# A change to a kernel

A Trainium2 kernel in raw Bass. Each change is traced through the code before it is run; then its result is given, and at the end why.

## The inputs

From the reference program:

~~~python
D_MODEL = 2048
BATCH = 1
SEQ = 256
DEPTH = 1
HEAD_DIM = 128
N_HEAD_SLOTS = 8
DILATED_GROUPS = ((128, 1), (512, 4), (2048, 16))
N_GROUPS = len(DILATED_GROUPS)
ATTN_WIDTH = N_HEAD_SLOTS * HEAD_DIM
POOL_WINDOWS = (2, 4, 8, 16)
N_POOL_GROUPS = len(POOL_WINDOWS)
POOL_WIDTH = D_MODEL // 2
POOL_GROUP = POOL_WIDTH // N_POOL_GROUPS
N_BRANCHES = 2
SPLIT_SIZES = (N_GROUPS * ATTN_WIDTH,
               N_GROUPS * ATTN_WIDTH,
               N_GROUPS * ATTN_WIDTH,
               ATTN_WIDTH,
               POOL_WIDTH,
               POOL_WIDTH,
               N_BRANCHES * D_MODEL)
IN_WIDTH = sum(SPLIT_SIZES)
DEEPNORM_ALPHA = (2.0 * DEPTH) ** 0.25
DEEPNORM_BETA = (8.0 * DEPTH) ** -0.25
LN_EPS = 1e-5
NEG_INF = -1e30
kernel_name = "hybrid_dilated_attn_pool_gated_deepnorm"
_drawn_inputs = setup_inputs
def setup_inputs(seed: int = 0) -> dict:
    key = jax.random.key(seed)
    ks = jax.random.split(key, 11)
    f32 = jnp.float32
    x = jax.random.normal(ks[0], (BATCH, SEQ, D_MODEL), f32)
    w_in = jax.random.normal(ks[1], (DEPTH, D_MODEL, IN_WIDTH), f32) * D_MODEL ** -0.5
    b_gate = jax.random.normal(ks[2], (DEPTH, N_BRANCHES * D_MODEL), f32) * 0.02
    w_pool = jax.random.normal(ks[3], (DEPTH, N_POOL_GROUPS, POOL_GROUP, POOL_GROUP), f32) * POOL_GROUP ** -0.5
    pool_scale = 1.0 + 0.02 * jax.random.normal(ks[4], (DEPTH, POOL_WIDTH), f32)
    w_proj_attn = jax.random.normal(ks[5], (DEPTH, ATTN_WIDTH, D_MODEL), f32) * ATTN_WIDTH ** -0.5 * DEEPNORM_BETA
    w_proj_pool = jax.random.normal(ks[6], (DEPTH, POOL_WIDTH, D_MODEL), f32) * POOL_WIDTH ** -0.5 * DEEPNORM_BETA
    w_out = jax.random.normal(ks[7], (DEPTH, D_MODEL, D_MODEL), f32) * D_MODEL ** -0.5 * DEEPNORM_BETA
    ln_gamma = 1.0 + 0.02 * jax.random.normal(ks[8], (DEPTH, D_MODEL), f32)
    ln_beta = 0.02 * jax.random.normal(ks[9], (DEPTH, D_MODEL), f32)
    return {"x": x, "w_in": w_in, "b_gate": b_gate, "w_pool": w_pool, "pool_scale": pool_scale,
            "w_proj_attn": w_proj_attn, "w_proj_pool": w_proj_pool, "w_out": w_out,
            "ln_gamma": ln_gamma, "ln_beta": ln_beta}
def setup_inputs(seed=0):
    import zlib
    import numpy as np
    out = dict(_drawn_inputs(seed))
    spreads = {}
    factors = {'b_gate': 8.0,
     'pool_scale': 8.0,
     'w_proj_attn': 3.109,
     'ln_gamma': 2.862,
     'ln_beta': 2.783}
    for name, (base, spread) in spreads.items():
        noise = np.random.default_rng([zlib.crc32(name.encode()), seed]).standard_normal(out[name].shape)
        drawn = base * np.exp(spread * noise) if base else spread * noise
        out[name] = __import__('jax').numpy.asarray(drawn.astype(out[name].dtype))
    for name, factor in factors.items():
        out[name] = (out[name] * factor).astype(out[name].dtype)
    return out
~~~

## The kernel

This version passes the check below. Parts that the changes do not touch are left out, as marked.

~~~python
from contextlib import ExitStack
import numpy as np
import concourse.bass as bass
from concourse import mybir
F32 = mybir.dt.float32
F32R = mybir.dt.float32r
ALU = mybir.AluOpType
ACT = mybir.ActivationFunctionType
P = 128
SEQ = 256
D_MODEL = 2048
HEADS = 8
HEAD_DIM = 128
DILATED = ((128, 1), (512, 4), (2048, 16))
GROUPS = len(DILATED)
POOL_WINDOWS = (2, 4, 8, 16)
POOL_GROUP = 256
POOL_WIDTH = D_MODEL // 2
POOL_TILES = POOL_WIDTH // P
POOL_STEPS = 4
POOL_COEFS = POOL_STEPS + 1
LN_EPS = 1e-5
ALPHA = 2.0 ** 0.25
SCALE = HEAD_DIM ** -0.5
NEG_INF = -1e30
TT = SEQ // P
KT = D_MODEL // P
OT = D_MODEL // P
HALF = KT // 2
CHUNK = KT * P
RING = 3
AHEAD = 2
WARM_UP = 8
PIECES = ((0, 2), (2, 4), (4, 8), (8, 12), (12, 16))
A_STEPS, A_CHUNKS = HEADS, 12
B_STEPS, B_CHUNKS = 4, 12
A_BANKED = A_CHUNKS - GROUPS
POOL_MAP = A_STEPS * A_CHUNKS
B_FIRST = POOL_MAP + 1
C_FIRST = B_FIRST + B_STEPS * B_CHUNKS
CHUNKS = C_FIRST + OT
BLOCK = 512
ROWS = 5
BLOCKS = D_MODEL // BLOCK
BLOCK_CHUNKS = OT // BLOCKS
BLOCK_KT = KT // BLOCK_CHUNKS
FROM = 1
V_FIRST, Z_ATTN, U_POOL, Z_POOL = 6, 9, 10, 11
SCORES_AFTER, SOFTMAX_SUM, PT_AFTER, PT_SPLIT = 6, 7, 8, 9
assert V_FIRST % RING == 0 and GROUPS == RING
S0 = GROUPS * P
THIRD = 512 + GROUPS * SEQ
S1 = GROUPS * SEQ
PTW = SEQ + P
PAD = 16
def banked(n, j):
    if n == 0:
        return j - min(max(j - V_FIRST, 0), GROUPS)
    return A_STEPS * A_BANKED + n - B_FIRST + j
def banked_per(n):
    return A_BANKED if n == 0 else B_CHUNKS
def layer_kernel(nc, xt_d, x_d, stream_d, bias_d, scale_d, gamma_d, rows_d, row_kind_d, ident_d, mask_d,
                 coef_d, inv_d, beta_d, out_d):
    with ExitStack() as ctx:
        def sem(name):
            return ctx.enter_context(nc.semaphore(name))
        def psum(name, shape):
            return ctx.enter_context(nc.psum_tensor(name, shape, F32))
        arena = ctx.enter_context(nc.sbuf_tensor("arena", [P, 206 * 256], F32))
        del arena
        base = nc.sbuf_base - 206 * 1024
        base = (base + 31) // 32 * 32
        def place(at, items):
            made = []
            for name, shape, dt in items:
                made.append(nc.alloc_sbuf_tensor_at(name, [P] + shape, dt, offset=at))
                at += 4 * int(np.prod(shape))
            return at, made
        at, (xt, w_raw, w_hi, w_lo, ident, coef, gate_bias, half_bias, pool_scale,
             nmax, smax, den, rden, stats, mv, rstd, shift_parts, shift,
             row_kind) = place(base, [
                 ("xt", [KT, 2, SEQ], F32R),
                 ("w_raw", [RING, CHUNK], F32), ("w_hi", [RING, CHUNK], F32R),
                 ("w_lo", [RING, CHUNK], F32R), ("ident", [P], F32),
                 ("coef", [POOL_TILES * POOL_COEFS], F32), ("gate_bias", [2 * OT], F32),
                 ("half_bias", [2 * OT], F32), ("pool_scale", [POOL_TILES], F32),
                 ("nmax", [8], F32), ("smax", [8], F32), ("den", [8], F32), ("rden", [8], F32),
                 ("stats", [TT, 2 * BLOCKS, 6], F32), ("mv", [TT, 8], F32), ("rstd", [8], F32),
                 ("shift_parts", [TT, 8], F32), ("shift", [8], F32),
                 ("row_kind", [8], F32)])
        at_ya = at
        at, (ya,) = place(at_ya, [("ya", [HEADS, 2, SEQ], F32R)])
        at_p = at
        at, (p_hi, p_lo) = place(at_p, [("p_hi", [POOL_TILES, SEQ], F32R),
                                        ("p_lo", [POOL_TILES, SEQ], F32R)])
        at_szp = at
        at, (szp, corr, gate_f, th_gate, gate, mixed_f, sum_f) = place(at, [
            ("szp", [POOL_TILES, SEQ], F32), ("corr", [2, SEQ], F32), ("gate_f", [2, SEQ], F32),
            ("th_gate", [2, SEQ], F32), ("gate", [2, SEQ], F32), ("mixed_f", [SEQ], F32),
            ("sum_f", [SEQ], F32)])
        at_phase = at
        end_a, (q_hi, q_lo, keys, v_hi, v_lo, mask, s_sb, pt, mixed_corr, silu_za,
                qk_f, u_pad, pool_a, pool_b, inv) = place(at_phase, [
                    ("q_hi", [GROUPS, SEQ], F32R), ("q_lo", [GROUPS, SEQ], F32R),
                    ("keys", [GROUPS, 2, SEQ], F32R),
                    ("v_hi", [TT, GROUPS * P], F32R),
                    ("v_lo", [TT, GROUPS * P], F32R), ("mask", [S0 + S1], F32),
                    ("s_sb", [S0 + S1], F32), ("pt", [GROUPS, 2, PTW], F32R),
                    ("mixed_corr", [SEQ], F32), ("silu_za", [SEQ], F32),
                    ("qk_f", [2, SEQ], F32), ("u_pad", [PAD + SEQ], F32), ("pool_a", [PAD + SEQ], F32),
                    ("pool_b", [PAD + SEQ], F32), ("inv", [POOL_TILES, PAD], F32)])
        _, (xt_raw,) = place(at_phase, [("xt_raw", [KT, SEQ], F32)])
        _, (zeros,) = place(at_ya, [("zeros", [512], F32R)])
        end_b, (yp, merged) = place(at_phase, [
            ("yp", [POOL_TILES, 2, SEQ], F32R), ("merged", [OT, 2, SEQ], F32R)])
        _, (yp_f,) = place(end_b - 2 * 2 * SEQ * 4, [("yp_f", [2, 2 * SEQ], F32)])
        _, (res,) = place(at_p, [("res", [TT, D_MODEL], F32)])
        _, (gamma, rows) = place(at_ya, [("gamma", [D_MODEL], F32), ("rows", [D_MODEL], F32)])
        _, (rows_hi, rows_signed) = place(at_phase, [
            ("rows_hi", [D_MODEL], F32), ("rows_signed", [D_MODEL], F32)])
        _, (shift_rows, row_parts) = place(at_szp, [
            ("shift_rows", [TT, P], F32R), ("row_parts", [D_MODEL], F32R)])
        _, (last_hi, last_lo, beta, shifted) = place(base, [
            ("last_hi", [CHUNK], F32R), ("last_lo", [CHUNK], F32R), ("beta", [D_MODEL], F32),
            ("shifted", [2, BLOCK], F32)])
        _, (corr_pair, pair_f) = place(at_szp, [("corr_pair", [2, SEQ], F32), ("pair_f", [2, SEQ], F32)])
        assert max(end_a, end_b) <= nc.sbuf_usable_end, (end_a, end_b, nc.sbuf_usable_end)
        proj_ps = psum("proj_ps", [P, 2, 512])
        attn_ps = psum("attn_ps", [P, 4 * 512])
        value_ps = psum("value_ps", [P, 512])
        mixed_ps = psum("mixed_ps", [P, 512])
        v_ps = (attn_ps[:, 1536:1536 + GROUPS * P], value_ps[:, 0:GROUPS * P])
        proj_pair = attn_ps[:, 0:1024].rearrange("p (b c) -> p b c", b=2)
        def block_sum(c, t):
            return (value_ps, mixed_ps)[t] if c % 2 == 0 else attn_ps[:, (2 + t) * 512:(3 + t) * 512]
        HALF_BLOCK = BLOCK // 2
        def last_sum(h):
            return attn_ps[:, 3 * 512:3 * 512 + HALF_BLOCK] if h == 0 else mixed_ps[:, 0:HALF_BLOCK]
        def norm_shift(c):
            return attn_ps[:, c * 512:(c + 1) * 512] if c < 2 else proj_ps[:, c - 2, :]
        x_landed = [sem(f"x_landed{q}") for q in range(len(PIECES))]
        consts_landed = sem("consts_landed")
        tail_landed = sem("tail_landed")
        piece_landed = [[sem(f"piece_landed{n}_{q}") for q in range(len(PIECES) - 1)] for n in range(2)]
        half_landed = sem("half_landed")
        piece_hi_done = sem("piece_hi_done")
        piece_lo_done = sem("piece_lo_done")
        raw_landed = [sem(f"raw_landed{s}") for s in range(RING)]
        zeros_ready = sem("zeros_ready")
        x_hi_done = sem("x_hi_done")
        x_lo_done = sem("x_lo_done")
        hi_split = sem("hi_split")
        lo_split = sem("lo_split")
        chunk_done = sem("chunk_done")
        act_evac = sem("act_evac")
        tanh_done = sem("tanh_done")
        proj_free = sem("proj_free")
        bias_ready = sem("bias_ready")
        qk_split = sem("qk_split")
# ... lines 160 to 182 left out
        row_turned = sem("row_turned")
        shift_rows_ready = sem("shift_rows_ready")
        norm_shift_ready = sem("norm_shift_ready")
        vec = sem("vec")
        var_ready = sem("var_ready")
        std_ready = sem("std_ready")
        shift_ready = sem("shift_ready")
        out_ready = sem("out_ready")
        out_landed = sem("out_landed")
        N_CONSTS = 6
        CONSTS = 16 * N_CONSTS
        block = ctx.enter_context(nc.Block())
        LAST = len(PIECES) - 1
        def piece_cols(q):
            return slice(PIECES[q][0] * P, PIECES[q][1] * P)
        def piece_arrival(n, q):
            return raw_landed[n] if q == LAST else piece_landed[n][q]
        def landed(eng, n, j, i, per):
            eng.wait_ge(raw_landed[(n + j) % RING], 16 * ((n + j) // RING + 1) + i * (16 * per // RING))
        @block.sync
        def _(sp):
            def load(slot, chunk):
                sp.dma_start(w_raw[:, slot, :], stream_d[chunk, :, :]).then_inc(raw_landed[slot], 16)
            def load_x(q):
                k = slice(*PIECES[q])
                sp.dma_start(xt_raw[:, k, :], xt_d[:, k, :]).then_inc(x_landed[q], 16)
            def load_piece(n, q):
                sp.dma_start(w_raw[:, n, piece_cols(q)], stream_d[n, :, piece_cols(q)]).then_inc(
                    piece_arrival(n, q), 16)
            load_x(0)
            load_x(1)
            load_piece(0, 1)
            load_piece(1, 1)
            for q in range(2, len(PIECES)):
                load_x(q)
                load_piece(0, q)
                load_piece(1, q)
            for half, signal in enumerate((half_landed, raw_landed[2])):
                cols = slice(half * HALF * P, (half + 1) * HALF * P)
                sp.dma_start(w_raw[:, 2, cols], stream_d[2, :, cols]).then_inc(signal, 16)
            sp.wait_ge(lo_split, 2)
            load(0, RING)
            for dst, src in ((ident[:, :], ident_d), (coef[:, :], coef_d), (gate_bias[:, :], bias_d),
                             (pool_scale[:, :], scale_d), (mask[:, :], mask_d), (inv[:, :, :], inv_d)):
                sp.dma_start(dst, src).then_inc(consts_landed, 16)
            for j in range(1, RING):
                sp.wait_ge(lo_split, 2 * (j + 1))
                load(j, RING + j)
            whole = (CHUNKS - RING) // RING
            with sp.Fori(1, whole) as i:
                for j in range(RING):
                    sp.wait_ge(lo_split, i * (2 * RING) + 2 * (j + 1))
                    sp.dma_start(w_raw[:, j, :],
                                 stream_d[bass.ds(i * RING + (RING + j), 1), :, :]
                                 .rearrange("a p n -> (a p) n")).then_inc(raw_landed[j], 16)
            for n in range(RING * (whole + 1), CHUNKS):
                sp.wait_ge(lo_split, 2 * (n - RING + 1))
                load(n % RING, n)
            for n in range(TT * BLOCKS):
                sp.wait_ge(out_ready, n + 1)
                t, cols = n // BLOCKS, slice(n % BLOCKS * BLOCK, (n % BLOCKS + 1) * BLOCK)
                sp.dma_start(out_d[t, :, cols], res[:, t, cols]).then_inc(out_landed, 16)
            sp.wait_ge(out_landed, 16 * TT * BLOCKS)
        @block.tensor
        def _(pe):
            mm, turn = nc.tensor.matmul, nc.tensor.transpose
            ring_hi = w_hi[:, :, :].rearrange("p r c -> p (r c)")
            ring_lo = w_lo[:, :, :].rearrange("p r c -> p (r c)")
            def product(out, a_hi, a_lo, b_hi, b_lo, first=True, last=True):
                mm(out, a_hi, b_hi, start=first, stop=False)
                mm(out, a_hi, b_lo, start=False, stop=False)
                return mm(out, a_lo, b_hi, start=False, stop=last)
            def k_tile(bank, tile, slot, k, first, last):
                cols = slice(k * P, (k + 1) * P)
                mm(bank, w_hi[:, slot, cols], tile.rearrange("p a s -> p (a s)"), start=first, stop=False)
                return mm(bank[:, SEQ:2 * SEQ], w_lo[:, slot, cols], tile[:, 0, :], start=False, stop=last)
            def chunk(n, j, i, per, moving):
                slot = (n + j) % RING
                for half in range(2):
                    pe.wait_ge(lo_split, 2 * (n + j) + half + 1 + i * (2 * per))
                    for k in range(half * HALF, (half + 1) * HALF):
                        bank, tile, first, last = moving(k)
                        done = k_tile(bank, tile, slot, k, first, last)
                done.then_inc(chunk_done, 1)
            def next_bank(n, j, i):
                pe.wait_ge(proj_free, FROM + banked(n, j) + i * banked_per(n))
            def from_x(bank):
                return lambda k: (proj_ps[:, bank, :], xt[:, k, :, :], k == 0, k == KT - 1)
            def first_chunks():
                for q, (before, upto) in enumerate(PIECES):
                    pe.wait_ge(x_lo_done, q + 1)
                    for n in range(2):
                        if q == LAST:
                            pe.wait_ge(lo_split, 2 * n + 2)
                        else:
                            pe.wait_ge(piece_lo_done, 2 * q + n + 1)
# ... lines 279 to 299 left out
            def turn_probs(i):
                pe.wait_ge(consts_landed, CONSTS)
                pe.wait_ge(probs_ready, i * 2 + 2)
                for g in range(GROUPS):
                    at = g * 512
                    turn(attn_ps[:, at:at + P], s_sb[:, g * P:(g + 1) * P], ident[:, :])
                    for kt in range(2):
                        src = S0 + g * SEQ + kt * P
                        done = turn(attn_ps[:, at + P + kt * P:at + 2 * P + kt * P],
                                    s_sb[:, src:src + P], ident[:, :])
                    done.then_inc(pt_ready, 1)
            def values(j, i):
                n = V_FIRST + j
                pe.wait_ge(lo_split, 2 * n + 2 + i * (2 * A_CHUNKS))
                if j == 0:
                    pe.wait_ge(v_split, FROM + i * TT)
# ... lines 316 to 360 left out
            with pe.Fori(1, A_STEPS) as i:
                head(i, False)
            pe.wait_ge(lo_split, 2 * POOL_MAP + 2)
            pe.wait_ge(pool_split, POOL_TILES)
            slot = POOL_MAP % RING
            for g in range(POOL_TILES // 2):
                for m in range(2):
                    for kk in range(2):
                        cols = slice((g * 2 + kk) * POOL_GROUP + m * P, (g * 2 + kk) * POOL_GROUP + (m + 1) * P)
                        last = product(attn_ps[:, g * 512 + m * SEQ:g * 512 + (m + 1) * SEQ],
                                       w_hi[:, slot, cols], w_lo[:, slot, cols],
                                       p_hi[:, 2 * g + kk, :], p_lo[:, 2 * g + kk, :],
                                       first=(kk == 0), last=(kk == 1))
                last.then_inc(pool_ready if g < POOL_TILES // 2 - 1 else chunk_done, 1)
            next_bank(B_FIRST, 0, 0)
            def from_y(k):
                bank, kk = k // HALF, k % HALF
                return (attn_ps[:, bank * 512:(bank + 1) * 512], (ya, yp)[bank][:, kk, :, :],
                        kk == 0, kk == HALF - 1)
# ... lines 380 to 389 left out
            def out_weights(n, part):
                return (last_hi, last_lo)[part][:, :] if n == CHUNKS - 1 else (w_hi, w_lo)[part][:, n % RING, :]
            def out_products(n, kk, t):
                c, k = (n - C_FIRST) // BLOCK_CHUNKS, (n - C_FIRST) % BLOCK_CHUNKS * BLOCK_KT + kk
                cols, tokens = slice(kk * BLOCK, (kk + 1) * BLOCK), slice(t * P, (t + 1) * P)
                if k == 0 and c >= 2:
                    pe.wait_ge(rows_added, TT * (c - 2) + t + 1)
                return product(block_sum(c, t)[:, :], merged[:, k, 0, tokens], merged[:, k, 1, tokens],
                               out_weights(n, 0)[:, cols], out_weights(n, 1)[:, cols], k == 0, k == KT - 1)
            pe.wait_ge(merged_split, OT - 1)
            for n in range(C_FIRST, CHUNKS - BLOCK_CHUNKS):
                if n == C_FIRST + BLOCK_CHUNKS - 1:
                    pe.wait_ge(merged_split, OT)
                for kk in range(BLOCK_KT):
                    if kk % 2 == 0:
                        pe.wait_ge(lo_split, 2 * n + kk // 2 + 1)
                    for t in range(TT):
                        done = out_products(n, kk, t)
                done.then_inc(chunk_done, 1)
            for n in range(CHUNKS - BLOCK_CHUNKS, CHUNKS):
                for kk in range(BLOCK_KT):
                    if kk % 2 == 0:
                        pe.wait_ge(lo_split, 2 * n + kk // 2 + 1)
                    done = out_products(n, kk, 0)
            done.then_inc(first_rows_done, 1)
            for h in range(2):
                pe.wait_ge(rows_added, (TT + 2, TT * 3)[h])
                for k in range(KT):
                    n, kk = CHUNKS - BLOCK_CHUNKS + k // BLOCK_KT, k % BLOCK_KT
                    cols = slice(kk * BLOCK + h * HALF_BLOCK, kk * BLOCK + (h + 1) * HALF_BLOCK)
                    done = product(last_sum(h), merged[:, k, 0, P:SEQ], merged[:, k, 1, P:SEQ],
                                   out_weights(n, 0)[:, cols], out_weights(n, 1)[:, cols], k == 0, k == KT - 1)
                done.then_inc(last_rows_done, 1)
            pe.wait_ge(shift_ready, 1)
            turn(value_ps[0:ROWS, 0:P], shift_parts[:, 1, 0:ROWS], ident[:, :]).then_inc(row_turned, 1)
            pe.wait_ge(rows_split, 1)
            pe.wait_ge(shift_rows_ready, 1)
            for c in range(1, BLOCKS):
                mm(norm_shift(c)[:, :], shift_rows[0:ROWS, 1, :], row_parts[0:ROWS, c * BLOCK:(c + 1) * BLOCK],
                   start=True, stop=True).then_inc(norm_shift_ready, 1)
        @block.scalar
        def _(act):
            activation = nc.scalar.activation
            for n in range(2):
                act.dma_start(w_raw[:, n, piece_cols(0)], stream_d[n, :, piece_cols(0)]).then_inc(
                    piece_landed[n][0], 16)
            def hi_part(slot, half):
                cols = slice(half * HALF * P, (half + 1) * HALF * P)
                activation(w_hi[:, slot, cols], w_raw[:, slot, cols], ACT.Copy).then_inc(hi_split, 1)
            def split_hi(n, j, i, per):
                landed(act, n, j, i, per)
                if n or j >= RING or per:
                    act.wait_ge(chunk_done, FROM + n + j - AHEAD + i * per)
                for half in range(2):
                    hi_part((n + j) % RING, half)
            def correction(n, j, i, per, pair=False):
                act.wait_ge(chunk_done, FROM + n + j + 1 + i * per)
                if pair:
                    act.wait_ge(proj_free, FROM + banked(n, j) - 2 + i * banked_per(n))
                    activation(corr_pair[:, :, :], proj_pair[:, :, SEQ:2 * SEQ], ACT.Copy).then_inc(act_evac, 1)
                else:
                    b = (n + j) % 2
                    activation(corr[:, b, :], proj_ps[:, b, SEQ:2 * SEQ], ACT.Copy).then_inc(act_evac, 1)
                act.wait_ge(proj_free, FROM + banked(n, j) + i * banked_per(n))
            for q, (before, upto) in enumerate(PIECES):
                act.wait_ge(x_landed[q], 16)
                activation(xt[:, before:upto, 0, :], xt_raw[:, before:upto, :], ACT.Copy).then_inc(x_hi_done, 1)
                for n in range(2):
                    act.wait_ge(piece_arrival(n, q), 16)
                    hi = activation(w_hi[:, n, piece_cols(q)], w_raw[:, n, piece_cols(q)], ACT.Copy)
                    if q == LAST:
                        hi.then_inc(hi_split, 2)
                    else:
                        hi.then_inc(piece_hi_done, 1)
            for half, arrival in enumerate((half_landed, raw_landed[2])):
                act.wait_ge(arrival, 16)
                hi_part(2, half)
            def exp_probs(i):
                act.wait_ge(max_ready, i + 1)
                for t, cols in ((0, slice(0, S0)), (1, slice(S0, S0 + S1))):
                    activation(s_sb[:, cols], s_sb[:, cols], ACT.Exp, bias=nmax[:, t:t + 1], scale=SCALE,
                               accum_out=den[:, t:t + 1]).then_inc(exp_done, 1)
            def v_hi_parts(i):
                act.wait_ge(chunk_done, FROM + V_FIRST + GROUPS + i * A_CHUNKS)
                for t in range(TT):
                    activation(v_hi[:, t, :], v_ps[t][:, :], ACT.Copy).then_inc(v_hi_done, 1)
            def head(i, first):
                for j in range(A_CHUNKS):
                    if j == SOFTMAX_SUM:
                        exp_probs(i)
                    if j == PT_SPLIT:
                        for g in range(GROUPS):
                            act.wait_ge(pt_ready, i * GROUPS + g + 1)
                            activation(pt[:, g, 0, :], attn_ps[:, g * 512:g * 512 + PTW],
                                       ACT.Copy).then_inc(pt_hi_done, 1)
                    if not first or j > 0:
                        split_hi(0, j + AHEAD, i, A_CHUNKS)
# ... lines 487 to 496 left out
                act.wait_ge(mixed_ready, i + 1)
                activation(mixed_corr[:, :], mixed_ps[:, SEQ:2 * SEQ], ACT.Copy).then_inc(mixed_corr_done, 1)
            head(0, True)
            with act.Fori(1, A_STEPS) as i:
                head(i, False)
            split_hi(POOL_MAP, AHEAD, 0, 0)
            act.wait_ge(chunk_done, FROM + POOL_MAP + 1)
            act.dma_start(res[:, :, :], x_d).then_inc(tail_landed, 16)
            for g in range(POOL_TILES // 2):
                act.wait_ge(yp_f_ready, g + 1)
                activation(yp[:, 2 * g:2 * g + 2, 0, :],
                           yp_f[:, g % 2, :].rearrange("p (m s) -> p m s", m=2), ACT.Copy).then_inc(yp_hi_done, 1)
            act.wait_ge(bias_ready, 1)
            with act.Fori(0, B_STEPS) as i:
# ... lines 511 to 518 left out
            act.wait_ge(chunk_done, FROM + C_FIRST)
            act.dma_start(gamma[:, :], gamma_d).then_inc(tail_landed, 16)
            act.dma_start(beta[:, :], beta_d).then_inc(tail_landed, 16)
            act.dma_start(rows[0:ROWS, :], rows_d).then_inc(tail_landed, 16)
            act.dma_start(row_kind[0:ROWS, 0:2], row_kind_d).then_inc(tail_landed, 16)
            whole = (OT - AHEAD) // RING
            with act.Fori(0, whole) as i:
# ... lines 526 to 530 left out
            for half in range(2):
                cols = slice(half * HALF * P, (half + 1) * HALF * P)
                activation(last_hi[:, cols], w_raw[:, (CHUNKS - 1) % RING, cols], ACT.Copy).then_inc(hi_split, 1)
            activation(rstd[:, 4:5], ident[:, 0:1], ACT.Sqrt)
            for t in range(TT):
                act.wait_ge(var_ready, t + 1)
                activation(rstd[:, t:t + 1], mv[:, t, 2:3], ACT.Sqrt).then_inc(std_ready, 1)
            act.wait_ge(row_turned, 1)
            activation(shift_rows[0:ROWS, 1, :], value_ps[0:ROWS, 0:P], ACT.Copy).then_inc(shift_rows_ready, 1)
        @block.vector
        def _(dve):
            tt, ts = nc.vector.tensor_tensor, nc.vector.tensor_scalar
            stt, copy = nc.vector.scalar_tensor_tensor, nc.vector.tensor_copy
            class Chain:
                count, per, i = 0, 0, 0
                def ready(self):
                    dve.wait_ge(vec, self.count + (self.i * self.per if self.per else 0))
                def add(self, ins):
                    ins.then_inc(vec, 1)
                    self.count += 1
                def link(self, ins):
                    self.add(ins)
                    self.ready()
# ... lines 554 to 556 left out
            def lo_part(slot, half):
                cols = slice(half * HALF * P, (half + 1) * HALF * P)
                tt(w_lo[:, slot, cols], w_raw[:, slot, cols], w_hi[:, slot, cols].bitcast(F32),
                   ALU.subtract).then_inc(lo_split, 1)
            def split_lo(n, j, i, per):
                slot = (n + j) % RING
                for half in range(2):
                    dve.wait_ge(hi_split, 2 * (n + j) + half + 1 + i * (2 * per))
                    lo_part(slot, half)
            def halves_summed(dst, n, j, i):
                dve.wait_ge(act_evac, banked(n, j) + 1 + i * banked_per(n))
                tt(dst, proj_ps[:, (n + j) % 2, 0:SEQ], corr[:, (n + j) % 2, :], ALU.add).then_inc(proj_free, 1)
            def freed(n, j, i):
                dve.wait_ge(proj_free, FROM + banked(n, j) + 1 + i * banked_per(n))
            nc.vector.memset(zeros[:, :].bitcast(F32), 0.0).then_inc(zeros_ready, 1)
            for q, (before, upto) in enumerate(PIECES):
                dve.wait_ge(x_hi_done, q + 1)
                tt(xt[:, before:upto, 1, :], xt_raw[:, before:upto, :], xt[:, before:upto, 0, :].bitcast(F32),
                   ALU.subtract).then_inc(x_lo_done, 1)
                for n in range(2):
                    if q == LAST:
                        dve.wait_ge(hi_split, 2 * n + 2)
                    else:
                        dve.wait_ge(piece_hi_done, 2 * q + n + 1)
                    lo = tt(w_lo[:, n, piece_cols(q)], w_raw[:, n, piece_cols(q)],
                            w_hi[:, n, piece_cols(q)].bitcast(F32), ALU.subtract)
                    if q == LAST:
                        lo.then_inc(lo_split, 2)
                    else:
                        lo.then_inc(piece_lo_done, 1)
            split_lo(0, 2, 0, 0)
            for pad in (u_pad, pool_a, pool_b):
                chain.add(nc.vector.memset(pad[:, 0:PAD], 0.0))
            chain.ready()
            def sigmoid(z, count, i, per):
                dve.wait_ge(tanh_done, count + i * per)
                chain.link(ts(gate[:, z, :], th_gate[:, z, :], 0.5, 0.5, ALU.mult, ALU.add))
            def masked_max(i):
                dve.wait_ge(scores_ready, i + 1)
                dve.wait_ge(consts_landed, CONSTS)
                chain.add(tt(s_sb[:, 0:2 * P], attn_ps[:, 2 * P:4 * P], mask[:, 0:2 * P], ALU.add))
                chain.link(tt(s_sb[:, 2 * P:S0], attn_ps[:, THIRD + P:THIRD + 2 * P], mask[:, 2 * P:S0], ALU.add))
                chain.add(nc.vector.memset(smax[:, 4:6], 0.0))
                for n, at, cols, rest in ((0, 0, slice(0, 2 * P), s_sb), (2, THIRD, slice(2 * P, S0), s_sb),
                                          (1, 512, slice(S0, S0 + S1), mask)):
                    chain.add(nc.vector.tensor_tensor_reduce(
                        s_sb[:, cols], attn_ps[:, at:at + cols.stop - cols.start], rest[:, cols], 1.0,
                        -3.0e38, ALU.add, ALU.max, smax[:, n:n + 1]))
                chain.ready()
                chain.link(tt(smax[:, 0:1], smax[:, 0:1], smax[:, 2:3], ALU.max))
                ts(nmax[:, 0:2], smax[:, 0:2], -SCALE, None, ALU.mult).then_inc(max_ready, 1)
            def normalise(i):
                dve.wait_ge(exp_done, i * 2 + 2)
                chain.link(nc.vector.reciprocal(rden[:, 0:2], den[:, 0:2]))
                for t, cols in ((0, slice(0, S0)), (1, slice(S0, S0 + S1))):
                    ts(s_sb[:, cols], s_sb[:, cols], rden[:, t:t + 1], None, ALU.mult).then_inc(probs_ready, 1)
            def pool(h):
                src = u_pad
                for k, dst in enumerate((pool_a, pool_b, pool_a, pool_b)):
                    back = PAD - 2 ** k
                    chain.link(stt(out=dst[:, PAD:PAD + SEQ], in0=src[:, back:back + SEQ],
# ... lines 618 to 625 left out
                chain.link(copy(tile_of(p_hi, h), sum_f[:, :]))
                tt(tile_of(p_lo, h), sum_f[:, :], tile_of(p_hi, h).bitcast(F32), ALU.subtract).then_inc(pool_split, 1)
            def tile_of(t, tile):
                return t[:, bass.ds(tile, 1), :].rearrange("p a s -> p (a s)")
            def split(src, parts, tile, signal):
                both = parts[:, bass.ds(tile, 1), :, :].rearrange("p a b s -> p (a b) s")
                chain.link(copy(both[:, 0, :], src))
                tt(both[:, 1, :], src, both[:, 0, :].bitcast(F32), ALU.subtract).then_inc(signal, 1)
            per_a = 28
            start_a = chain.count
            def head(i, first):
# ... lines 637 to 676 left out
                dve.wait_ge(mixed_corr_done, i + 1)
                tt(mixed_f[:, :], mixed_ps[:, 0:SEQ], mixed_corr[:, :], ALU.add).then_inc(mixed_free, 1)
                dve.wait_ge(mixed_free, FROM + i + 1)
                chain.link(tt(mixed_f[:, :], mixed_f[:, :], silu_za[:, :], ALU.mult))
# ... lines 681 to 727 left out
            def add_rows(c, t):
                at = res[:, t, c * BLOCK:(c + 1) * BLOCK]
                stt(out=at, in0=at, scalar=ALPHA, in1=block_sum(c, t)[:, :],
                    op0=ALU.mult, op1=ALU.add).then_inc(rows_added, 1)
            def statistics(c, t):
                dve.wait_ge(rows_added, TT * c + t + 1)
                chain.add(nc.vector.bn_stats(stats[:, t, c, :], res[:, t, c * BLOCK:(c + 1) * BLOCK]))
            def times_gamma(c, t):
                at = res[:, t, c * BLOCK:(c + 1) * BLOCK]
                chain.add(tt(at, at, gamma[:, c * BLOCK:(c + 1) * BLOCK], ALU.mult))
            def last_half(h):
                cols = slice((BLOCKS - 1) * BLOCK + h * HALF_BLOCK, (BLOCKS - 1) * BLOCK + (h + 1) * HALF_BLOCK)
                at = res[:, 1, cols]
                dve.wait_ge(last_rows_done, h + 1)
                stt(out=at, in0=at, scalar=ALPHA, in1=last_sum(h), op0=ALU.mult, op1=ALU.add).then_inc(rows_added, 1)
                dve.wait_ge(rows_added, TT * (BLOCKS - 1) + 1 + h + 1)
                chain.add(nc.vector.bn_stats(stats[:, 1, BLOCKS - 1 + h, :], at))
                if h == 1:
                    variance(1)
                chain.ready()
                chain.add(tt(at, at, gamma[:, cols], ALU.mult))
            def variance(t):
                chain.ready()
                chain.link(nc.vector.bn_aggr(mv[:, t, 0:2], stats[:, t, 0:BLOCKS + t, :].rearrange("p a s -> p (a s)")))
                ts(mv[:, t, 2:3], mv[:, t, 1:2], LN_EPS, None, ALU.add).then_inc(var_ready, 1)
            def token_rstd(t):
                dve.wait_ge(std_ready, t + 1)
                chain.add(nc.vector.reciprocal(rstd[:, 2 + t:3 + t], rstd[:, t:t + 1]))
            def token_shift(t, parts):
                chain.ready()
                for out in (shift[:, t:t + 1], shift_parts[:, t, 0:1].bitcast(F32R),
                            shift_parts[:, t, 1:2].bitcast(F32R))[0:3 if parts else 1]:
                    chain.add(stt(out=out, in0=mv[:, t, 0:1], scalar=-1.0, in1=rstd[:, 2 + t:3 + t],
                                  op0=ALU.mult, op1=ALU.mult))
                chain.ready()
            def normalise_here(t, c):
                cols = slice(c * BLOCK, (c + 1) * BLOCK)
                at = res[:, t, cols]
                chain.link(stt(out=shifted[:, c % 2, :], in0=gamma[:, cols], scalar=shift[:, t:t + 1],
                               in1=beta[:, cols], op0=ALU.mult, op1=ALU.add))
                stt(out=at, in0=at, scalar=rstd[:, 2 + t:3 + t], in1=shifted[:, c % 2, :],
                    op0=ALU.mult, op1=ALU.add).then_inc(out_ready, 1)
            def normalise_rows(t, c):
                dve.wait_ge(norm_shift_ready, c)
                at = res[:, t, c * BLOCK:(c + 1) * BLOCK]
                stt(out=at, in0=at, scalar=rstd[:, 2 + t:3 + t], in1=norm_shift(c)[:, :],
                    op0=ALU.mult, op1=ALU.add).then_inc(out_ready, 1)
            def split_rows():
                chain.link(copy(rows_hi[0:ROWS, :].bitcast(F32R), rows[0:ROWS, :]))
                chain.link(ts(rows_signed[0:ROWS, :], rows_hi[0:ROWS, :], row_kind[0:ROWS, 1:2], None, ALU.mult))
                stt(out=row_parts[0:ROWS, :], in0=rows[0:ROWS, :], scalar=row_kind[0:ROWS, 0:1],
                    in1=rows_signed[0:ROWS, :], op0=ALU.mult, op1=ALU.add).then_inc(rows_split, 1)
            chain.link(nc.vector.memset(shift_parts[:, :, :], 1.0))
            for e in range(OT - 1):
                if e + AHEAD < OT - 1:
                    split_lo(C_FIRST, e + AHEAD, 0, 0)
                if e + AHEAD == OT - 1:
                    for half in range(2):
                        cols = slice(half * HALF * P, (half + 1) * HALF * P)
                        dve.wait_ge(hi_split, 2 * (CHUNKS - 1) + half + 1)
                        tt(last_lo[:, cols], w_raw[:, (CHUNKS - 1) % RING, cols], last_hi[:, cols].bitcast(F32),
                           ALU.subtract).then_inc(lo_split, 1)
                if e % BLOCK_CHUNKS == BLOCK_CHUNKS - 1:
                    c = e // BLOCK_CHUNKS
# ... lines 792 to 821 left out
def _mask():
    t, s = np.arange(SEQ)[:, None], np.arange(SEQ)[None, :]
    tiles = []
    for tile in range(TT):
        for window, dilation in DILATED:
            sees = (s <= t) & (t - s <= window) & ((t - s) % dilation == 0)
            m = np.where(sees, 0.0, NEG_INF).astype(np.float32)
            tiles.append(m[tile * P:(tile + 1) * P, :(tile + 1) * P])
    return np.ascontiguousarray(np.concatenate(tiles, axis=1))
def _pool_tables():
    coef = np.zeros((POOL_TILES, POOL_COEFS), np.float32)
    inv = np.zeros((POOL_TILES, PAD), np.float32)
    for tile in range(POOL_TILES):
        w = POOL_WINDOWS[tile * P // POOL_GROUP]
        coef[tile, :int(np.log2(w))] = 1.0
        coef[tile, POOL_STEPS] = 1.0 / w
        inv[tile] = 1.0 / np.minimum(np.arange(1, PAD + 1), w).astype(np.float32)
    return (np.ascontiguousarray(np.broadcast_to(coef.reshape(1, -1), (P, POOL_TILES * POOL_COEFS))),
            np.ascontiguousarray(np.broadcast_to(inv.reshape(1, POOL_TILES, PAD), (P, POOL_TILES, PAD))))
def _tiles(w):
    k, n = w.shape
    return w.reshape(k // P, P, n // P, P).transpose(2, 1, 0, 3)
def _stream(w_in, w_pool, w_proj_attn, w_proj_pool, w_out):
    cols = _tiles(w_in)
    qkv = GROUPS * HEADS
    z_attn, u_pool, z_pool = 3 * qkv, 3 * qkv + HEADS, 3 * qkv + HEADS + POOL_TILES
    gates = z_pool + POOL_TILES
    stream = np.empty((CHUNKS, P, CHUNK), np.float32)
    n = 0
    for h in range(HEADS):
        order = [part * qkv + g * HEADS + h for g in range(GROUPS) for part in range(2)]
        order += [None] * GROUPS + [z_attn + h, u_pool + h, z_pool + h]
        for j, tile in enumerate(order):
            if tile is not None:
                stream[n + j] = cols[tile].reshape(P, CHUNK)
        values = cols[2 * qkv + h:3 * qkv:HEADS].transpose(1, 2, 0, 3).reshape(P, GROUPS, CHUNK)
        stream[n + V_FIRST:n + V_FIRST + GROUPS] = values.transpose(1, 0, 2)
        n += A_CHUNKS
    stream[n] = w_pool.reshape(4, 2, P, POOL_GROUP).transpose(2, 0, 1, 3).reshape(P, CHUNK)
    n += 1
    attn, pool = _tiles(w_proj_attn), _tiles(w_proj_pool)
    last = w_out.reshape(BLOCK_CHUNKS, BLOCK_KT, P, BLOCKS, BLOCK).transpose(3, 0, 2, 1, 4)
    for d in range(OT):
        stream[n] = cols[gates + d].reshape(P, CHUNK)
        stream[n + 1] = cols[gates + OT + d].reshape(P, CHUNK)
        stream[n + 2] = np.concatenate([attn[d], pool[d]], axis=1).reshape(P, CHUNK)
        n += 3
    stream[n:] = last.reshape(OT, P, CHUNK)
    return stream
def kernel(x, w_in, b_gate, w_pool, pool_scale, w_proj_attn, w_proj_pool, w_out, ln_gamma, ln_beta):
    import concourse.bacc as bacc
    from concourse.bass_utils import run_bass_kernel_spmd
    x = np.asarray(x)[0]
    w_in, b_gate, w_pool, pool_scale, w_proj_attn, w_proj_pool, w_out, ln_gamma, ln_beta = (
        np.asarray(a)[0] for a in (w_in, b_gate, w_pool, pool_scale, w_proj_attn, w_proj_pool, w_out,
                                   ln_gamma, ln_beta))
    coef, inv = _pool_tables()
    arrays = {
        "xt": x.T.reshape(KT, P, SEQ).transpose(1, 0, 2),
        "x_rows": x.reshape(TT, P, D_MODEL).transpose(1, 0, 2),
        "weights": _stream(w_in, w_pool, w_proj_attn, w_proj_pool, w_out),
        "gate_bias": b_gate.reshape(2 * OT, P).T,
        "pool_scale": pool_scale.reshape(POOL_TILES, P).T,
        "gamma_row": ln_gamma.reshape(1, D_MODEL).repeat(P, axis=0),
        "rows": np.stack([ln_gamma, ln_gamma, ln_gamma, ln_beta, ln_beta]),
        "row_kind": np.array([(0, 1), (1, -1), (0, 1), (0, 1), (1, -1)], np.float32),
        "identity": np.eye(P, dtype=np.float32),
        "mask": _mask(),
        "pool_coef": coef,
        "pool_inv": inv,
        "beta_row": ln_beta.reshape(1, D_MODEL).repeat(P, axis=0),
    }
    arrays = {f"in_{k}": np.ascontiguousarray(v) for k, v in arrays.items()}
    nc = bacc.Bacc("TRN2", target_bir_lowering=False, num_devices=1)
    args = [nc.dram_tensor(k, v.shape, mybir.dt.from_np(v.dtype), kind="ExternalInput").ap()
            for k, v in arrays.items()]
    args.append(nc.dram_tensor("out_rows", (TT, P, D_MODEL), F32, kind="ExternalOutput").ap())
    layer_kernel(nc, *args)
    r = run_bass_kernel_spmd(nc, [arrays], core_ids=[0])
    return r.results[0]["out_rows"].reshape(1, SEQ, D_MODEL)
~~~

## The check

Each version is built for the chip and then run in the instruction-level simulator with its race detector on. The run must end, and the outputs must be finite and agree with the reference within bounds. A version can fail by a data race, a semaphore race, a deadlock, NaN or inf, wrong values, a read of memory that it has not written, or a refusal by the build. The simulator fills memory that was never written with NaN and refuses most reads of bytes that still belong to an earlier tile. The race detector takes semaphore waits and drains, with what follows from them, as order. Queue order serves between TensorE's matmuls and transposes, except in the row-tile case below; on another engine it does not order a compute instruction's write after an earlier compute instruction's read, whatever the distance. It also counts as data races, when nothing orders them, two engines on one PSUM bank and 32-partition quadrant, reads included; two matmuls from different row tiles of one tiling mode into one bank and quadrant; and two Pool instructions in which different Q7 cores both read or both write the same 16 partitions, the cores being counted from each operand's start partition. A wait on an engine's compute instruction covers its earlier compute instructions. Most reads of SBUF or PSUM bytes last written under another tensor's name are refused, padding included.

## Change 1, to the kernel above

~~~diff
--- before.py
+++ after.py
@@ -30,8 +30,9 @@
 CHUNK = KT * P
 RING = 3
 AHEAD = 2
-WARM_UP = 8
+WARM_UP = 13
 PIECES = ((0, 2), (2, 4), (4, 8), (8, 12), (12, 16))
+PIECE_COLS = SEQ + 2 * P
 A_STEPS, A_CHUNKS = HEADS, 12
 B_STEPS, B_CHUNKS = 4, 12
 A_BANKED = A_CHUNKS - GROUPS
@@ -59,7 +60,7 @@
     return A_STEPS * A_BANKED + n - B_FIRST + j
 def banked_per(n):
     return A_BANKED if n == 0 else B_CHUNKS
-def layer_kernel(nc, xt_d, x_d, stream_d, bias_d, scale_d, gamma_d, rows_d, row_kind_d, ident_d, mask_d,
+def layer_kernel(nc, short_d, long_d, x_d, stream_d, bias_d, scale_d, gamma_d, rows_d, row_kind_d, ident_d, mask_d,
                  coef_d, inv_d, beta_d, out_d):
     with ExitStack() as ctx:
         def sem(name):
@@ -109,7 +110,7 @@
                     ("mixed_corr", [SEQ], F32), ("silu_za", [SEQ], F32),
                     ("qk_f", [2, SEQ], F32), ("u_pad", [PAD + SEQ], F32), ("pool_a", [PAD + SEQ], F32),
                     ("pool_b", [PAD + SEQ], F32), ("inv", [POOL_TILES, PAD], F32)])
-        _, (xt_raw,) = place(at_phase, [("xt_raw", [KT, SEQ], F32)])
+        _, (first_raw,) = place(at_phase, [("first_raw", [KT * PIECE_COLS], F32)])
         _, (zeros,) = place(at_ya, [("zeros", [512], F32R)])
         end_b, (yp, merged) = place(at_phase, [
             ("yp", [POOL_TILES, 2, SEQ], F32R), ("merged", [OT, 2, SEQ], F32R)])
@@ -138,10 +139,9 @@
             return attn_ps[:, 3 * 512:3 * 512 + HALF_BLOCK] if h == 0 else mixed_ps[:, 0:HALF_BLOCK]
         def norm_shift(c):
             return attn_ps[:, c * 512:(c + 1) * 512] if c < 2 else proj_ps[:, c - 2, :]
-        x_landed = [sem(f"x_landed{q}") for q in range(len(PIECES))]
+        piece_landed = [sem(f"piece_landed{q}") for q in range(len(PIECES))]
         consts_landed = sem("consts_landed")
         tail_landed = sem("tail_landed")
-        piece_landed = [[sem(f"piece_landed{n}_{q}") for q in range(len(PIECES) - 1)] for n in range(2)]
         half_landed = sem("half_landed")
         piece_hi_done = sem("piece_hi_done")
         piece_lo_done = sem("piece_lo_done")
@@ -195,39 +195,37 @@
         LAST = len(PIECES) - 1
         def piece_cols(q):
             return slice(PIECES[q][0] * P, PIECES[q][1] * P)
-        def piece_arrival(n, q):
-            return raw_landed[n] if q == LAST else piece_landed[n][q]
+        def piece_raw(q):
+            return first_raw[:, PIECES[q][0] * PIECE_COLS:PIECES[q][1] * PIECE_COLS]
+        def piece_x(q):
+            before, upto = PIECES[q]
+            return piece_raw(q)[:, 0:(upto - before) * SEQ].rearrange("p (k s) -> p k s", s=SEQ)
+        def piece_w(n, q):
+            before, upto = PIECES[q]
+            at = (upto - before) * (SEQ + n * P)
+            return piece_raw(q)[:, at:at + (upto - before) * P]
         def landed(eng, n, j, i, per):
-            eng.wait_ge(raw_landed[(n + j) % RING], 16 * ((n + j) // RING + 1) + i * (16 * per // RING))
+            loads = (n + j) // RING + int((n + j) % RING == 2)
+            eng.wait_ge(raw_landed[(n + j) % RING], 16 * loads + i * (16 * per // RING))
         @block.sync
         def _(sp):
             def load(slot, chunk):
                 sp.dma_start(w_raw[:, slot, :], stream_d[chunk, :, :]).then_inc(raw_landed[slot], 16)
-            def load_x(q):
-                k = slice(*PIECES[q])
-                sp.dma_start(xt_raw[:, k, :], xt_d[:, k, :]).then_inc(x_landed[q], 16)
-            def load_piece(n, q):
-                sp.dma_start(w_raw[:, n, piece_cols(q)], stream_d[n, :, piece_cols(q)]).then_inc(
-                    piece_arrival(n, q), 16)
-            load_x(0)
-            load_x(1)
-            load_piece(0, 1)
-            load_piece(1, 1)
-            for q in range(2, len(PIECES)):
-                load_x(q)
-                load_piece(0, q)
-                load_piece(1, q)
+            for q, (before, upto) in enumerate(PIECES):
+                src = short_d[q, :, :] if q < 2 else long_d[q - 2, :, :]
+                sp.dma_start(piece_raw(q), src).then_inc(piece_landed[q], 16)
             for half, signal in enumerate((half_landed, raw_landed[2])):
                 cols = slice(half * HALF * P, (half + 1) * HALF * P)
                 sp.dma_start(w_raw[:, 2, cols], stream_d[2, :, cols]).then_inc(signal, 16)
-            sp.wait_ge(lo_split, 2)
             load(0, RING)
+            load(1, RING + 1)
             for dst, src in ((ident[:, :], ident_d), (coef[:, :], coef_d), (gate_bias[:, :], bias_d),
-                             (pool_scale[:, :], scale_d), (mask[:, :], mask_d), (inv[:, :, :], inv_d)):
+                             (pool_scale[:, :], scale_d)):
                 sp.dma_start(dst, src).then_inc(consts_landed, 16)
-            for j in range(1, RING):
-                sp.wait_ge(lo_split, 2 * (j + 1))
-                load(j, RING + j)
+            sp.wait_ge(lo_split, 2 * RING)
+            load(2, RING + 2)
+            for dst, src in ((mask[:, :], mask_d), (inv[:, :, :], inv_d)):
+                sp.dma_start(dst, src).then_inc(consts_landed, 16)
             whole = (CHUNKS - RING) // RING
             with sp.Fori(1, whole) as i:
                 for j in range(RING):
@@ -430,9 +428,6 @@
         @block.scalar
         def _(act):
             activation = nc.scalar.activation
-            for n in range(2):
-                act.dma_start(w_raw[:, n, piece_cols(0)], stream_d[n, :, piece_cols(0)]).then_inc(
-                    piece_landed[n][0], 16)
             def hi_part(slot, half):
                 cols = slice(half * HALF * P, (half + 1) * HALF * P)
                 activation(w_hi[:, slot, cols], w_raw[:, slot, cols], ACT.Copy).then_inc(hi_split, 1)
@@ -452,11 +447,10 @@
                     activation(corr[:, b, :], proj_ps[:, b, SEQ:2 * SEQ], ACT.Copy).then_inc(act_evac, 1)
                 act.wait_ge(proj_free, FROM + banked(n, j) + i * banked_per(n))
             for q, (before, upto) in enumerate(PIECES):
-                act.wait_ge(x_landed[q], 16)
-                activation(xt[:, before:upto, 0, :], xt_raw[:, before:upto, :], ACT.Copy).then_inc(x_hi_done, 1)
+                act.wait_ge(piece_landed[q], 16)
+                activation(xt[:, before:upto, 0, :], piece_x(q), ACT.Copy).then_inc(x_hi_done, 1)
                 for n in range(2):
-                    act.wait_ge(piece_arrival(n, q), 16)
-                    hi = activation(w_hi[:, n, piece_cols(q)], w_raw[:, n, piece_cols(q)], ACT.Copy)
+                    hi = activation(w_hi[:, n, piece_cols(q)], piece_w(n, q), ACT.Copy)
                     if q == LAST:
                         hi.then_inc(hi_split, 2)
                     else:
@@ -571,14 +565,14 @@
             nc.vector.memset(zeros[:, :].bitcast(F32), 0.0).then_inc(zeros_ready, 1)
             for q, (before, upto) in enumerate(PIECES):
                 dve.wait_ge(x_hi_done, q + 1)
-                tt(xt[:, before:upto, 1, :], xt_raw[:, before:upto, :], xt[:, before:upto, 0, :].bitcast(F32),
+                tt(xt[:, before:upto, 1, :], piece_x(q), xt[:, before:upto, 0, :].bitcast(F32),
                    ALU.subtract).then_inc(x_lo_done, 1)
                 for n in range(2):
                     if q == LAST:
                         dve.wait_ge(hi_split, 2 * n + 2)
                     else:
                         dve.wait_ge(piece_hi_done, 2 * q + n + 1)
-                    lo = tt(w_lo[:, n, piece_cols(q)], w_raw[:, n, piece_cols(q)],
+                    lo = tt(w_lo[:, n, piece_cols(q)], piece_w(n, q),
                             w_hi[:, n, piece_cols(q)].bitcast(F32), ALU.subtract)
                     if q == LAST:
                         lo.then_inc(lo_split, 2)
@@ -868,6 +862,13 @@
         n += 3
     stream[n:] = last.reshape(OT, P, CHUNK)
     return stream
+def _first(xt, stream):
+    k_tiles = np.concatenate([xt.transpose(1, 0, 2).reshape(P, KT, SEQ),
+                              stream[0].reshape(P, KT, P), stream[1].reshape(P, KT, P)], axis=2)
+    pieces = [np.concatenate([k_tiles[:, before:upto, cols].reshape(P, -1)
+                              for cols in (slice(0, SEQ), slice(SEQ, SEQ + P), slice(SEQ + P, PIECE_COLS))], axis=1)
+              for before, upto in PIECES]
+    return np.stack(pieces[:2]), np.stack(pieces[2:])
 def kernel(x, w_in, b_gate, w_pool, pool_scale, w_proj_attn, w_proj_pool, w_out, ln_gamma, ln_beta):
     import concourse.bacc as bacc
     from concourse.bass_utils import run_bass_kernel_spmd
@@ -876,10 +877,13 @@
         np.asarray(a)[0] for a in (w_in, b_gate, w_pool, pool_scale, w_proj_attn, w_proj_pool, w_out,
                                    ln_gamma, ln_beta))
     coef, inv = _pool_tables()
+    stream = _stream(w_in, w_pool, w_proj_attn, w_proj_pool, w_out)
+    first_short, first_long = _first(x.T.reshape(KT, P, SEQ), stream)
     arrays = {
-        "xt": x.T.reshape(KT, P, SEQ).transpose(1, 0, 2),
+        "first_short": first_short,
+        "first_long": first_long,
         "x_rows": x.reshape(TT, P, D_MODEL).transpose(1, 0, 2),
-        "weights": _stream(w_in, w_pool, w_proj_attn, w_proj_pool, w_out),
+        "weights": stream,
         "gate_bias": b_gate.reshape(2 * OT, P).T,
         "pool_scale": pool_scale.reshape(POOL_TILES, P).T,
         "gamma_row": ln_gamma.reshape(1, D_MODEL).repeat(P, axis=0),
~~~

### Trace

1. Hunks in order.
 - Constants: `WARM_UP` 8 to 13; new `PIECE_COLS` = 256 + 256 = 512.
 - Signature: `xt_d` becomes `short_d, long_d`.
 - SBUF: `xt_raw` (16 KiB) becomes `first_raw` (8192 fp32, 32 KiB) at `at_phase`.
 - Semaphores: five `x_landed` and the 2x4 `piece_landed` become five `piece_landed`.
 - Helpers `piece_raw`, `piece_x`, `piece_w`; a new count in `landed`.
 - SP: one DMA per piece; chunks 3 and 4 loaded without a wait; four constants early, `mask` and `inv` after `lo_split` 6.
 - ACT: two DMAs and the per-chunk arrival waits go; sources become `piece_x`, `piece_w`.
 - DVE: the same sources.
 - Host: `_first`, two new arrays.

2. Host layout against device slices. `_first` gives `k_tiles` as [P, 16, 512]: x in 0..255, chunk 0 in 256..383, chunk 1 in 384..511. A piece is the three column groups flattened k-major. For piece (0, 2): x is 512 elements, chunk 0 is 512..767, chunk 1 is 768..1023. On the device `at = (upto - before) * (SEQ + n * P)` gives 2*256 = 512 for n = 0 and 2*384 = 768 for n = 1, length 256. For piece (12, 16): `first_raw` 6144..8191, x 1024 long, chunks at 1024 and 1536, each 512 long. These agree. `stream[0].reshape(P, KT, P)` is k-major, as `piece_cols` expects in `w_hi`. The shapes stack as (2, 128, 1024) and (3, 128, 2048), indexed by `short_d[q]` and `long_d[q - 2]`. The dictionary order first_short, first_long, x_rows, weights matches the signature.

3. Operand shapes. `piece_x(q)` is [P, k, 256] against `xt[:, before:upto, 0, :]`, the same shape. `piece_w` is [P, k*128] against `w_hi[:, n, piece_cols(q)]`, the same. All operands are fp32-sized in SBUF and on all 128 partitions, so start quadrants agree. Each DMA has partitions in dim 0 and a contiguous row. Nothing illegal appears.

4. What does the larger `first_raw` cover? Byte offsets from `at_phase`: q_hi 0, q_lo 3072, keys 6144, v_hi 12288, v_lo 15360, mask 18432, s_sb 23040, pt 27648 to 36864, mixed_corr 36864, silu_za 37888, qk_f 38912, u_pad 40960. `first_raw` ends at 32768. So mask, s_sb and part of pt are newly overlapped. The early memsets of `u_pad`, `pool_a`, `pool_b` start at 40960, clear of it. `zeros` is at `at_ya`, below `at_phase`. `end_a` is past 44000, so the footprint does not grow.

5. Does the `mask` DMA overwrite bytes still being read? SP first runs `sp.wait_ge(lo_split, 2 * RING)`, that is 6. DVE increments `lo_split` by 2 for each chunk on the last piece (2, then 4), and then `split_lo(0, 2, 0, 0)` takes it to 6. A wait covers DVE's earlier instructions, so every `piece_x` and `piece_w` read on DVE is finished. ACT's reads precede them through `x_hi_done`, `piece_hi_done` and `hi_split`. The DMA is ordered after both engines' reads.

6. Can DVE's own write to `s_sb` race with its earlier reads of `first_raw`? Queue order does not serve there. `masked_max` waits on `scores_ready`, raised by PE, and on `consts_landed` 96, whose last increments come from DMAs issued after `lo_split` 6. That second path alone orders the write. `pt` is written by ACT after `pt_ready`; `turn_probs` waits on `consts_landed` and on `probs_ready`, which follows `masked_max`. The low half of `pt` is written in left-out lines of `head`; the ACT half precedes it as printed through `pt_hi_done`.

7. Stale-name reads: are s_sb, mask and pt fully rewritten before use? mask is 1152 columns, and `_mask` yields 3*128 + 3*256 = 1152. `masked_max` writes s_sb 0..383 with `tt`, and the reduce for `slice(S0, S0 + S1)` writes 384..1151 while reading mask. Every s_sb column is written before `exp_probs`. The ACT part of pt writes all PTW = 384 columns per group. No `first_raw` byte is read under these names in the printed lines.

8. Loads 3 and 4 without a wait: is there an earlier reader of `w_raw` slots 0 and 1? Chunks 0 and 1 now pass only through `first_raw`; ACT and DVE read `piece_w`. The slots have no earlier use. Chunk 5 into slot 2 waits for `lo_split` 6, after chunk 2's hi and lo reads.

9. Arrival counts. Slot 0 receives chunk 3 first, so chunk 3 needs 16: `loads` = 3//3 + 0 = 1. Chunk 4: 1. Chunk 2's second half gives `raw_landed[2]` 16, so chunk 5 needs 32: 5//3 + 1 = 2. With `per` 12, each head adds 4 loads per slot and the formula adds 64. Middle trip: chunk 100 (slot 1) gives 33, and the loads 4, 7, ..., 100 number 33. Last: CHUNKS = 161; chunk 160, slot 1, 53, with loads 4..160 also 53; chunk 159 gives 53; chunk 158 gives 52 + 1 = 53, counting chunk 2. Some callers of `landed` are left out; they are not guessed at.

10. Could a wait be met by a different DMA? The Trainium skill's DMA page warns that two DMAs in flight on one semaphore may fill each other's count. Each `piece_landed[q]` has one DMA. `raw_landed[2]` gets chunk 5 only after chunk 2 is consumed. For slot 0, chunk 6 is issued at `lo_split` 8, after chunk 3's split. `consts_landed` has several in flight, but the printed waits ask for the full 96 = 6*16, and six DMAs still raise it.

11. Deadlock. SP's wait for 6 needs pieces, half 0 and half 1 of chunk 2, all issued before it. ACT's splits of pieces and chunk 2 wait on no consts and no `chunk_done`; DVE likewise. The loop's first wait, `1 * 6 + 2` = 8, needs chunk 3, already issued. `split_hi` for chunk 3 waits for `chunk_done` 2, unchanged. The delayed mask is needed only by waits after that point.

12. Removed ACT waits on `piece_arrival`: each `piece_w` read now relies on `act.wait_ge(piece_landed[q], 16)`, the one DMA bringing x and both chunks. DVE follows ACT through `x_hi_done`. The removed ACT DMAs have no remaining printed waiter.

13. `WARM_UP` = 13: its use is left out. As a count of matmuls on `zeros` it would only lengthen the start; no printed semaphore constant depends on it.

14. Weighing: no fault in the printed lines. The riskiest new access is the `mask` DMA, with the s_sb writes, over `first_raw`; `sp.wait_ge(lo_split, 2 * RING)` closes it. The remaining doubt is in unseen lines that use `WARM_UP` or `landed`. The forecast is a pass.

Verdict before the run: it passes the check (chance of passing: 91 in 100).

### Result

The version passed the check. It also gave the right result on a Trainium2 chip.

## Why change 1 passed

A near version failed with a data race:

~~~text
RaceCondition: Single-core race (core 0)
WRITE(mask_83) without proper synchronization with prior op WRITE(first_raw_93) that updates piece_landed3 to 16, but this WRITE only waited on piece_landed3 >= 0. Both are SDMA packets (numbered per (queue, engine) ring, over the whole run, in the order their producers registered them): prior is packets on HWDGE queue of SP (qSPDynamicHW) engines 0,1,2,3,4,5,6,7,8,9,10,11,12,13,14,15 (#3 on engine 0); current is packets on HWDGE queue of SP (qSPDynamicHW) engines 0,1,2,3,4,5,6,7,8,9,10,11,12,13,14,15 (#13 on engine 0): same ring (engine 0), but no packet from #3 up to (not including) #13 carr [cut]
[cut]
~~~

From that version to this one:

~~~diff
--- before.py
+++ after.py
@@ -221,8 +221,10 @@
             load(1, RING + 1)
             for dst, src in ((ident[:, :], ident_d), (coef[:, :], coef_d), (gate_bias[:, :], bias_d),
-                             (pool_scale[:, :], scale_d), (mask[:, :], mask_d), (inv[:, :, :], inv_d)):
+                             (pool_scale[:, :], scale_d)):
                 sp.dma_start(dst, src).then_inc(consts_landed, 16)
             sp.wait_ge(lo_split, 2 * RING)
             load(2, RING + 2)
+            for dst, src in ((mask[:, :], mask_d), (inv[:, :, :], inv_d)):
+                sp.dma_start(dst, src).then_inc(consts_landed, 16)
             whole = (CHUNKS - RING) // RING
             with sp.Fori(1, whole) as i:
~~~

The easiest break is the `mask` load. `first_raw` holds 8192 fp32 elements, 32768 bytes per partition from `at_phase`, and `mask` lies at 18432 to 23040 of the same bytes. That is inside piece 3, which covers 16384 to 24576. The old `xt_raw` ended at 16384, below `mask`.

In the near version the `mask` DMA followed `load(1, RING + 1)` with no wait. The message names this pair: WRITE(mask) against WRITE(first_raw), `piece_landed3` waited only to 0, both on SP's queue and the same ring. The deciding rule is in the message and in the Trainium skill's DMA page: sharing a queue or an engine does not order a DMA's write after an earlier DMA's write, and the issuing engine has to wait.

Here both moved DMAs follow `sp.wait_ge(lo_split, 2 * RING)`. The value 6 needs DVE's last-piece splits and chunk 2's two halves. DVE's splits follow ACT's, and ACT waited on every `piece_landed[q]` for 16. So the writes into `first_raw` have landed, and the reads by both engines are over.

The four constants left early lie below `at_phase`. `inv`, at 44224, lies past `first_raw` too, so its move was not needed for this overlap.

The trace in hindsight. Step 5 decided it: it closes the `mask` DMA with the wait for 6. It argues from reads; the same chain through ACT's waits on `piece_landed[q]` orders the landing that the near version's message names. The offsets in step 4 recount correctly, as do the load counts in step 9 (33 for chunk 100, 53 for the last three chunks). The list in step 4 is short: bytes 16384 to 18432, the upper part of `v_lo`, are newly covered as well. Step 13 rested on a left-out use of `WARM_UP`, and steps 6 and 9 left lines of `head` and callers of `landed` open; the pass settles those for this check, and the right result on the chip agrees.

To carry over. When a staging buffer that shares SBUF bytes with later tensors grows, recompute which tensors it now covers, and check that each DMA into them waits on its issuing engine for the staging loads and their readers, since the same queue does not order a DMA's write after an earlier DMA's write.
